# A change to a kernel

A Trainium2 kernel in Tile for eight cores. Each change is traced through the code before it is run; then its result is given, and at the end why.

## The reference

~~~python
import jax, jax.numpy as jnp
from jax import lax
import numpy as np
D_MODEL = 1024
BATCH = 1
SEQ = 512
DEPTH = 1
D_CONV = 512
CONV_GROUPS = 8
CONV_WIDTH = 3
HG_HEADS = 4
HG_KD = 128
HG_VD = 128
D_HG = HG_HEADS * HG_KD
D_MIX = D_CONV + D_HG
D_IN = 3 * D_CONV + 4 * D_HG
CHUNK = 32
PEER_HEADS = 8
N_KEYS = 128
N_EXPERTS = N_KEYS * N_KEYS
D_QUERY = 256
HALF_Q = D_QUERY // 2
PEER_TOPK = 16
TOKEN_BLOCK = 128
EPS = 1e-6
kernel_name = "hymba_conv_hgrn2_peer_block"
def rmsnorm(x, gain):
    x32 = x.astype(jnp.float32)
    y = x32 * lax.rsqrt(jnp.mean(x32 * x32, axis=-1, keepdims=True) + EPS)
    return (y * gain.astype(jnp.float32)).astype(x.dtype)
def group_rmsnorm(x, gain, groups):
    shp = x.shape
    xg = x.reshape(shp[:-1] + (groups, shp[-1] // groups)).astype(jnp.float32)
    y = xg * lax.rsqrt(jnp.mean(xg * xg, axis=-1, keepdims=True) + EPS)
    return (y.reshape(shp) * gain.astype(jnp.float32)).astype(x.dtype)
def short_conv_mixer(c_gate, h, b_gate, conv_w, gain):
    u = c_gate * h
    s = u.shape[1]
    up = jnp.pad(u, ((0, 0), (CONV_WIDTH - 1, 0), (0, 0)))
    y = conv_w[0] * up[:, 0:s]
    for j in range(1, CONV_WIDTH):
        y = y + conv_w[j] * up[:, j:j + s]
    y = b_gate * y
    return group_rmsnorm(y, gain, CONV_GROUPS)
def hgrn2_mixer(q, f_pre, v, g, lb, gain):
    f32 = jnp.float32
    bsz, s, _ = q.shape
    n_chunks = s // CHUNK
    def heads(t):
        return t.reshape(bsz, n_chunks, CHUNK, HG_HEADS, -1).transpose(0, 3, 1, 2, 4)
    qh = heads(jax.nn.silu(q.astype(f32)) * (HG_KD ** -0.5))
    f = lb + (1.0 - lb) * jax.nn.sigmoid(f_pre.astype(f32))
    kh = heads(1.0 - f)
    logf = heads(jnp.log(f))
    vh = heads(v.astype(f32))
    G = jnp.cumsum(logf, axis=3)
    G_last = G[:, :, :, -1:, :]
    q_dec = qh * jnp.exp(G)
    k_dec = kh * jnp.exp(-G)
    causal = jnp.tril(jnp.ones((CHUNK, CHUNK), dtype=bool))
    A = jnp.einsum('bhnck,bhnsk->bhncs', q_dec, k_dec)
    A = jnp.where(causal, A, 0.0)
    o_intra = jnp.einsum('bhncs,bhnsv->bhncv', A, vh)
    k_end = kh * jnp.exp(G_last - G)
    decay = jnp.exp(G_last[:, :, :, 0, :])
    def step(state, xs):
        dec_n, k_n, v_n, q_n = xs
        o_n = jnp.einsum('bhck,bhkv->bhcv', q_n, state)
        state = dec_n[..., None] * state + jnp.einsum('bhck,bhcv->bhkv', k_n, v_n)
        return state, o_n
    state0 = jnp.zeros((bsz, HG_HEADS, HG_KD, HG_VD), f32)
    _, o_inter = lax.scan(step, state0, (jnp.moveaxis(decay, 2, 0), jnp.moveaxis(k_end, 2, 0),
                                         jnp.moveaxis(vh, 2, 0), jnp.moveaxis(q_dec, 2, 0)))
    o = o_intra + jnp.moveaxis(o_inter, 0, 2)
    o = o * lax.rsqrt(jnp.mean(o * o, axis=-1, keepdims=True) + EPS) * gain.astype(f32)
    o = o * jax.nn.silu(heads(g.astype(f32)))
    o = o.transpose(0, 2, 3, 1, 4).reshape(bsz, s, HG_HEADS * HG_VD)
    return o.astype(q.dtype)
def peer_ffn(x, wq, keys, u_tab, v_tab):
    bsz, s, d = x.shape
    t = bsz * s
    xt = x.reshape(t, d)
    q = (xt @ wq).reshape(t, PEER_HEADS, 2, HALF_Q)
    scores = jnp.einsum('thpd,hpnd->thpn', q, keys).astype(jnp.float32)
    s_top, i_top = lax.top_k(scores, PEER_TOPK)
    cand = (s_top[:, :, 0, :, None] + s_top[:, :, 1, None, :]).reshape(t, PEER_HEADS, PEER_TOPK * PEER_TOPK)
    c_score, c_idx = lax.top_k(cand, PEER_TOPK)
    i1 = jnp.take_along_axis(i_top[:, :, 0], c_idx // PEER_TOPK, axis=-1)
    i2 = jnp.take_along_axis(i_top[:, :, 1], c_idx % PEER_TOPK, axis=-1)
    expert = i1 * N_KEYS + i2
    gates = jax.nn.softmax(c_score, axis=-1)
    n_blocks = t // TOKEN_BLOCK
    def block(args):
        xb, eb, gb = args
        u = jnp.take(u_tab, eb, axis=0)
        a = jax.nn.gelu(jnp.einsum('td,thkd->thk', xb, u).astype(jnp.float32), approximate=False)
        w = (gb * a).astype(xb.dtype)
        vv = jnp.take(v_tab, eb, axis=0)
        return jnp.einsum('thk,thkd->td', w, vv)
    y = lax.map(block, (xt.reshape(n_blocks, TOKEN_BLOCK, d),
                        expert.reshape(n_blocks, TOKEN_BLOCK, PEER_HEADS, PEER_TOPK),
                        gates.reshape(n_blocks, TOKEN_BLOCK, PEER_HEADS, PEER_TOPK)))
    return y.reshape(bsz, s, d)
def setup_float32(seed: int = 0) -> dict:
    key = jax.random.key(0)
    ks = jax.random.split(key, 16)
    f32 = jnp.float32
    nrm = lambda k, shp: jax.random.normal(k, shp, f32)
    return {
        "x": nrm(ks[0], (BATCH, SEQ, D_MODEL)),
        "norm_mix": 1.0 + 0.02 * nrm(ks[1], (DEPTH, D_MODEL)),
        "w_in": nrm(ks[2], (DEPTH, D_MODEL, D_IN)) * D_MODEL ** -0.5,
        "conv_w": nrm(ks[3], (DEPTH, CONV_WIDTH, D_CONV)) * CONV_WIDTH ** -0.5,
        "conv_gain": 1.0 + 0.02 * nrm(ks[4], (DEPTH, D_CONV)),
        "hg_lb_logits": 0.1 * nrm(ks[5], (DEPTH + 1, D_HG)),
        "hg_gain": 1.0 + 0.02 * nrm(ks[6], (DEPTH, HG_VD)),
        "w_out": nrm(ks[7], (DEPTH, D_MIX, D_MODEL)) * D_MIX ** -0.5,
        "norm_ffn": 1.0 + 0.02 * nrm(ks[8], (DEPTH, D_MODEL)),
        "peer_wq": nrm(ks[9], (DEPTH, D_MODEL, PEER_HEADS * D_QUERY)) * D_MODEL ** -0.5,
        "peer_keys": nrm(ks[10], (DEPTH, PEER_HEADS, 2, N_KEYS, HALF_Q)) * HALF_Q ** -0.5,
        "peer_u": nrm(ks[11], (DEPTH, N_EXPERTS, D_MODEL)) * D_MODEL ** -0.5,
        "peer_v": nrm(ks[12], (DEPTH, N_EXPERTS, D_MODEL)) * PEER_HEADS ** -0.5,
        "norm_f": 1.0 + 0.02 * nrm(ks[13], (D_MODEL,)),
    }
def reference_float32(x, norm_mix, w_in, conv_w, conv_gain, hg_lb_logits, hg_gain, w_out,
              norm_ffn, peer_wq, peer_keys, peer_u, peer_v, norm_f):
    lb_all = jnp.cumsum(jax.nn.softmax(hg_lb_logits.astype(jnp.float32), axis=0), axis=0)
    splits = [D_CONV, 2 * D_CONV, 3 * D_CONV, 3 * D_CONV + D_HG, 3 * D_CONV + 2 * D_HG, 3 * D_CONV + 3 * D_HG]
    for l in range(DEPTH):
        h = rmsnorm(x, norm_mix[l])
        proj = h @ w_in[l]
        c_gate, hc, b_gate, q, f_pre, v, g = jnp.split(proj, splits, axis=-1)
        conv_out = short_conv_mixer(c_gate, hc, b_gate, conv_w[l], conv_gain[l])
        hg_out = hgrn2_mixer(q, f_pre, v, g, lb_all[l], hg_gain[l])
        mix = jnp.concatenate([conv_out, hg_out], axis=-1)
        x = x + mix @ w_out[l]
        h2 = rmsnorm(x, norm_ffn[l])
        x = x + peer_ffn(h2, peer_wq[l], peer_keys[l], peer_u[l], peer_v[l])
    return rmsnorm(x, norm_f)
_drawn_inputs = setup_float32
def setup_float32(seed=0):
    import zlib
    import numpy as np
    out = dict(_drawn_inputs(seed))
    spreads = {}
    factors = {'conv_gain': 8.456,
     'hg_lb_logits': 5.408,
     'hg_gain': 12.493,
     'norm_ffn': 8.644,
     'norm_f': 7.547}
    for name, (base, spread) in spreads.items():
        noise = np.random.default_rng([zlib.crc32(name.encode()), seed]).standard_normal(out[name].shape)
        drawn = base * np.exp(spread * noise) if base else spread * noise
        out[name] = __import__('jax').numpy.asarray(drawn.astype(out[name].dtype))
    for name, factor in factors.items():
        out[name] = (out[name] * factor).astype(out[name].dtype)
    return out
def setup_inputs():
    return {k: jnp.asarray(v).astype(jnp.bfloat16) for k, v in setup_float32(0).items()}
def reference(**inputs):
    out = reference_float32(**{k: v.astype(jnp.float32) for k, v in inputs.items()})
    return jax.tree.map(lambda v: v.astype(jnp.bfloat16), out)
~~~

## The kernel

This version passes the check below. Parts that the changes do not touch are left out, as marked.

~~~python
from contextlib import ExitStack
from concourse import mybir
import concourse.bass as bass
BF = mybir.dt.bfloat16
F32 = mybir.dt.float32
U32 = mybir.dt.uint32
U16 = mybir.dt.uint16
U8 = mybir.dt.uint8
AF = mybir.ActivationFunctionType
OP = mybir.AluOpType
EPS = 1e-6
G8 = [list(range(8))]
# ... lines 13 to 24 left out
NB = 1
TB = 512 // NB
TO = 64 // NB
# ... lines 28 to 30 left out
NT = TB // 128
NC = TB // 32
GB = 4 // NB
CB = [(0, 1, 16), (1, 1, 8), (2, 2, 5), (4, 4, 3), (8, 8, 1)]
NCAND = sum(na * nb for _, na, nb in CB)
def kernel(tc, ins, outs):
    nc = tc.nc
    with ExitStack() as st:
        body(st, tc, nc, ins, outs)
def body(st, tc, nc, ins, outs):
    cst = st.enter_context(tc.sbuf_pool(name="cst", bufs=1))
    wk = st.enter_context(tc.sbuf_pool(name="wk", bufs=1))
    mstack = ExitStack()
    mp = mstack.enter_context(tc.sbuf_pool(name="mp", bufs=1))
    ps = st.enter_context(tc.psum_pool(name="ps", bufs=1))
    dr = st.enter_context(tc.tile_pool(name="dr", bufs=1, space=bass.MemoryType.DRAM))
    def bank(name, k, dt=F32):
        return ps.tile([128, 512 if dt == F32 else 1024], dt, name=name, tag=f"k{k}", bufs=1)
    def after(later, *earlier):
        for e in earlier:
            tc.add_manual_dep(later.ins, e.ins.name, mybir.DependencyInfo(mybir.DependencyClass.NoSync, mybir.DependencyReason.DATA), reason="order")
        return later
    class InOrder:
        def __init__(self, eng):
            self.eng, self.last = eng, None
        def __getattr__(self, name):
            fn = getattr(self.eng, name)
            def call(*a, **k):
                got = fn(*a, **k)
                if self.last is not None:
                    after(got, self.last)
                self.last = got
                return got
            return call
    ve, ac, pe = InOrder(nc.vector), InOrder(nc.scalar), InOrder(nc.tensor)
    prm = cst.tile([24, 128], BF, name="prm")
# ... lines 67 to 77 stand in the diff
            if red:
                kw["op"] = op
            inc = cc.remote_dma_broadcast_einops(o, i, remote_sem=cc.sems[0], **kw)
            cc.wait_inc(cc.sems[0], inc, acquire=[o], acquire_for_writing=[i] if red else [])
    x_in = ins["x"][0]
    xt = mp.tile([128, 4, 1024], BF, name="xt")
    for t in range(4):
# ... lines 85 to 87 left out
    wt = mp.tile([128, 8, 576], BF, name="wt")
    wr = ins["w_in"][0].rearrange("(k p) c -> p k c", p=128)
    for dst, off, n, idx in ((0, 2048, 128, hid), (256, 512, 64, pid), (320, 2560, 64, pid), (128, 1536, 128, hid),
                             (384, 0, 64, pid), (448, 3072, 64, pid), (512, 1024, 64, pid)):
        nc.sync.dma_start(out=wt[:, :, dst:dst + n], in_=wr[:, :, bass.ds(idx * n + off, n)])
    wq = mp.tile([128, 8, 256], BF, name="wq")
    nc.sync.dma_start(out=wq[:], in_=ins["peer_wq"][0].rearrange("(k p) c -> p k c", p=128))
    kys = mp.tile([128, 2, 128], BF, name="kys")
    nc.sync.dma_start(out=kys[:], in_=ins["peer_keys"][0, 0].rearrange("t n d -> n t d"))
    vs = wk.tile([128, 16, 1024], BF, name="vs")
    u_src = ins["peer_u"][0].rearrange("(i e) d -> e i d", e=128)
    v_src = ins["peer_v"][0].rearrange("(i e) d -> e i d", e=128)
    for c4 in range(2):
        nc.sync.dma_start(out=vs[:, c4 * 4:(c4 + 1) * 4], in_=u_src[:, c4 * 4:(c4 + 1) * 4])
    xown = mp.tile([128, DW], BF, name="xown")
    for d in range(ND):
        nc.sync.dma_start(out=xown[d * TO:(d + 1) * TO, :], in_=x_in[bass.ds(pid * TO, TO), d * DW:(d + 1) * DW])
    wo = mp.tile([128, 8, 1024], BF, name="wo")
    for hf in range(2):
        nc.sync.dma_start(out=wo[hf * 64:(hf + 1) * 64],
# ... lines 108 to 119 stand in the diff
    gp.memset(epst[:], EPS)
    def late_constants():
        ones = cst.tile([128, 64], BF, name="ones")
        gp.memset(ones[:], 1.0)
        rmask = cst.tile([128, 16, 32], F32, name="rmask")
        gp.memset(rmask[:], 1.0)
        gp.memset(rmask[:, :, 0:1], 0.0)
        mask4 = cst.tile([128, 4], BF, name="mask4")
        gp.memset(mask4[:], 1.0)
        gp.affine_select(mask4[:], mask4[:], pattern=[[-32, 4]], compare_op=OP.is_ge, fill=0.0, base=0, channel_multiplier=1)
        gp.affine_select(mask4[:], mask4[:], pattern=[[32, 4]], compare_op=OP.is_ge, fill=0.0, base=31, channel_multiplier=-1)
        cmask = cst.tile([128, 128], BF, name="cmask")
        gp.memset(cmask[:], 1.0)
        gp.affine_select(cmask[:], cmask[:], pattern=[[1, 128]], compare_op=OP.is_ge, fill=0.0, base=0, channel_multiplier=-1)
        for j in range(1, 4):
            gp.affine_select(cmask[:, j * 32:(j + 1) * 32], cmask[:, j * 32:(j + 1) * 32], pattern=[[0, 32]],
                             compare_op=OP.is_ge, fill=0.0, base=-32 * j, channel_multiplier=1)
        pairm = cst.tile([128, ND, TO], F32, name="pairm")
        gp.memset(pairm[:], 0.0)
# ... lines 139 to 148 stand in the diff
    rs = mp.tile([128, NT], F32, name="rs")
    def sumsq(t, lo, hi, eng, acc):
        junk = mp.tile([128, 1024], BF, name="junk", bufs=2)
        if eng is ac:
            ac.activation(junk[:, lo:hi], xt[:, t, lo:hi], AF.Square, accum_out=acc)
        else:
            ve.scalar_tensor_tensor(junk[:, lo:hi], xt[:, t, lo:hi], 1.0, xt[:, t, lo:hi], op0=OP.mult, op1=OP.mult, accum_out=acc)
    sumsq(0, 0, 1024, ac, ss[:, 0:1])
    sumsq(1, 0, 1024, ve, ss[:, 1:2])
    ve.tensor_scalar(rs[:, 0:2], ss[:, 0:2], 1.0 / 1024, EPS, op0=OP.mult, op1=OP.add)
    gp.tensor_tensor(rs[:, 0:2], rs[:, 0:2], mhalf[:, 0:2], op=OP.pow)
# ... lines 160 to 165 stand in the diff
    tps = [bank("tp", k2, BF) for k2 in range(4)]
    def x_transposes(t0):
        for k2 in range(4):
            for kk in range(2):
                for t in (t0, t0 + 1):
                    o0 = kk * 512 + t * 128
                    k = k2 * 2 + kk
                    pe.transpose(tps[k2][:, o0:o0 + 128], xt[:, t, k * 128:(k + 1) * 128], idn[:])
    x_transposes(0)
    ve.tensor_scalar(xt[:, 2], xt[:, 2], rs[:, 2:3], None, op0=OP.mult)
    ve.tensor_scalar(xt[:, 3], xt[:, 3], rs[:, 3:4], None, op0=OP.mult)
    pp = bank("pp", 7, BF)
    pe.transpose(pp[:, 0:24], prm[:], idn[0:24, 0:24])
    prc = cst.tile([128, 24], F32, name="prc")
    ve.tensor_copy(prc[:], pp[:, 0:24])
    lbd = cst.tile([128, 3], F32, name="lbd")
    ve.tensor_sub(lbd[:, 1:2], prc[:, 20:21], prc[:, 21:22])
    ac.activation(lbd[:, 0:1], lbd[:, 1:2], AF.Sigmoid)
    x_transposes(2)
    ones, rmask, mask4, cmask, pairm, pair8 = late_constants()
    dg = cst.tile([64, 3, 64], BF, name="dg")
    for j in range(3):
        gp.tensor_scalar(dg[:, j], idn[0:64, 0:64], prc[0:64, 16 + j:17 + j], None, op0=OP.mult)
    for k in (0, 2, 1, 3, 4, 6, 5, 7):
        src = tps[k // 2][:, k % 2 * 512:(k % 2 + 1) * 512]
        if k in (2, 3, 6):
            ac.activation(ht[:, k], src, AF.Copy, scale=prc[:, k:k + 1])
# ... lines 193 to 204 left out
    def prep_wq(p, k_, eng):
        tp = bank("tq", k_, BF)
        for k in range(8):
            pe.transpose(tp[:, k * 128:(k + 1) * 128], wq[:, k, p * 128:(p + 1) * 128], idn[:])
        evac(eng, wqT[:, p].rearrange("p a b -> p (a b)"), tp[:])
    def prep_ky(k_, eng):
        tp = bank("tky", k_, BF)
        for p in range(2):
            pe.transpose(tp[:, p * 128:(p + 1) * 128], kys[:, p], idn[:])
        evac(eng, kyT[:].rearrange("p a b -> p (a b)"), tp[:, 0:256])
    pms = {}
    def mh_mul(k, k_):
        pm = pms[k] = bank("pm", k_)
        for kk in range(2):
            for p in range(2):
                o0 = kk * 256 + p * 128
                pe.matmul(pm[:, o0:o0 + 128], lhsT=wqT[:, p, k + kk], rhs=kyT[:, p], start=True, stop=True)
    def mh_keep(k, eng):
        evac(eng, mh[:, k:k + 2].rearrange("p a b -> p (a b)"), pms[k][:])
    ut = wk.tile([128, 16, 8, 128], BF, name="ut")
    hold = []
    tus = {}
    def u_turn(i, k_):
        tus[i] = bank("tu", k_, BF)
        for k in range(8):
# ... lines 230 to 235 stand in the diff
            pe.matmul(p[0:m, 0:TB], lhsT=wt[:, k, c0:c0 + m], rhs=ht[:, k], start=(k == 0), stop=(k == 7))
        return p
    pf = proj(0, 128, "pf", 4)
    sf = mp.tile([128, TB], F32, name="sf")
    ac.activation(sf[:], pf[:, 0:TB], AF.Sigmoid)
    ac.preload_act_table_set("natural_log_exp_and_others")
    kh = mp.tile([128, TB], F32, name="kh")
    ve.tensor_scalar(kh[:], sf[:], lbd[:, 2:3], lbd[:, 1:2], op0=OP.mult, op1=OP.add)
# ... lines 244 to 282 stand in the diff
    kvp, kvs = [], []
    for v2 in range(2):
        kv = bank("kv", 2 + v2)
        kvs.append(kv[:, 0:32 * NC].rearrange("p (v n) -> p n v", n=NC))
        ve.memset(kvs[v2][:, 0], 0.0)
        kvp.append(kv)
    for v2 in range(2):
        for t in range(NT):
# ... lines 291 to 352 stand in the diff
    coll(mr[:].rearrange("p r c t -> p r (c t)"), pay[:].rearrange("p s c t -> p s (c t)"), stream="a", rearrange="R p S f -> S p R f")
    prep_wq(1, 1, ve)
# ... lines 355 to 389 stand in the diff
    junk = mp.tile([128, 1024], BF, name="junk", bufs=2)
# ... lines 391 to 398 stand in the diff
    ac.preload_act_table_set("gelu_and_others")
    h2 = mp.tile([128, DW], BF, name="h2")
    ve.tensor_scalar(h2[:], x1[:], r1[:], None, op0=OP.mult)
# ... lines 402 to 407 stand in the diff
                     prc[:, 8:16].rearrange("p (d j) -> p j d", j=NJ).unsqueeze(3).to_broadcast([128, NJ, ND, TO]),
                     op=OP.mult)
    ha = wk.tile([128, 8, 8, TO], BF, name="ha")
    coll(ha[:].rearrange("p r k t -> p r (k t)"), hs[:].rearrange("p k t -> p (k t)"), stream="b", repeat="R p f -> S p R f")
# ... lines 412 to 429 stand in the diff
    gp.iota(iox[:], [[1, 128], [0, 16]], base=0, channel_multiplier=0, allow_small_or_imprecise_dtypes=True)
    R = [dict() for _ in range(GB)]
    def score(g):
        sc = bank("sc", (0, 7, 6, 2)[g])
        hg = w2.tile([128, 8, 8, 16], BF, name="hg", bufs=4)
        (ve if g < 2 else gp).tensor_copy(hg[:], ha[:, :, :, g * 16:(g + 1) * 16].rearrange("p r k t -> p k r t"))
        for k in range(8):
            pe.matmul(sc[:, 0:256], lhsT=hg[:, k].rearrange("p r t -> p (r t)"), rhs=mh[:, k], start=(k == 0), stop=(k == 7))
        R[g]["sc"] = sc
    def route1(g):
        sc = R[g]["sc"]
# ... lines 441 to 508 stand in the diff
        for c in range(3):
            pe.transpose(tp[0:16, c * 128:(c + 1) * 128], lst[:, c], idn[:])
        ls = w2.tile([16, 8, 3, 16], BF, name="ls")
        ac.activation(ls[:].rearrange("k s c t -> k c s t"), tp[0:16, 0:384].rearrange("k (c s t) -> k c s t", c=3, s=8), AF.Copy)
        lr = w2.tile([128, 3, 16], BF, name="lr")
        coll(lr[:].rearrange("p c t -> p (c t)"), ls[:].rearrange("k s c t -> k s (c t)"), stream="l", rearrange="R k S f -> S (R k) f")
        R[g]["lr"] = lr
    def route3(g):
        lr = R[g]["lr"]
        e1 = w2.tile([128, 128, 16], BF, name="e1")
        e2 = w2.tile([128, 128, 16], BF, name="e2")
        shp = [128, 128, 16]
        ve.tensor_tensor(e2[:], iox[:], lr[:, 1].unsqueeze(1).to_broadcast(shp), op=OP.is_equal)
# ... lines 522 to 537 stand in the diff
    ag = w2.tile([128, 16, TB], BF, name="ag", bufs=1)
    def upass(i):
        pu = bank("pu", 4 + i % 2)
        for k in range(8):
# ... lines 542 to 552 stand in the diff
            R[g]["yb"] = w2.tile([128, 1024], BF, name="yb")
        yb = R[g]["yb"]
        py = bank("py", 6 + h)
        for i in range(16):
            pe.matmul(py[:], lhsT=wv[:, i].rearrange("p r t -> p (r t)"),
                      rhs=vs[:, i, h * 512:(h + 1) * 512], start=(i == 0), stop=(i == 15))
        if h == 0:
            ac.activation(yb[:, 0:512], py[:], AF.Copy)
        else:
# ... lines 562 to 607 stand in the diff
~~~

## The check

Each version is built for the chip and then run in the instruction-level simulator with its race detector on. The run must end, and the outputs must be finite and agree with the reference within bounds. A version can fail by a data race, a semaphore race, a deadlock, NaN or inf, wrong values, a read of memory that it has not written, or a refusal by the build. The simulator fills memory that was never written with NaN and refuses most reads of bytes that still belong to an earlier tile. Tile gives a tile its slot at its first write; tiles of one tag take their slots in the order in which the code first writes them, while other ready work may be reordered; a deadlock over slots is found when the kernel is built. The race detector takes semaphore waits and drains, with what follows from them, as order. Queue order serves between TensorE's matmuls and transposes, except in the row-tile case below; on another engine it does not order a compute instruction's write after an earlier compute instruction's read, whatever the distance. It also counts as data races, when nothing orders them, two engines on one PSUM bank and 32-partition quadrant, reads included; two matmuls from different row tiles of one tiling mode into one bank and quadrant; and two Pool instructions in which different Q7 cores both read or both write the same 16 partitions, the cores being counted from each operand's start partition. A wait on an engine's compute instruction covers its earlier compute instructions. Most reads of SBUF or PSUM bytes last written under another tensor's name are refused, padding included.

## Change 1, to the kernel above

~~~diff
--- before.py
+++ after.py
@@ -67,11 +67,7 @@
     ve.memset(prm[:], 0.0)
     ac.dma_start(out=prm[0:8, :], in_=ins["norm_mix"][0].rearrange("(a b) -> a b", b=128))
     ac.dma_start(out=prm[8:16, :], in_=ins["norm_ffn"][0].rearrange("(a b) -> a b", b=128))
-    ac.dma_start(out=prm[16:19, 0:64], in_=ins["conv_w"][0])
-    ac.dma_start(out=prm[19:20, 0:64], in_=ins["conv_gain"][:, :])
     ac.dma_start(out=prm[20:22, :], in_=ins["hg_lb_logits"][:, :])
-    ac.dma_start(out=prm[22:23, 64:128], in_=ins["hg_gain"][:, :])
-    ac.preload_act_table_set("sigmoid_and_others")
     def coll(o, i, op=None, stream=None, **kw):
         red = "reduce" in kw
         with tc.collective(replica_groups=G8, shared_outs=[o], shared_ins=[i] if red else [], sems=1, stream=stream) as cc:
@@ -108,12 +104,15 @@
                           in_=ins["w_out"][0, hf * 512:(hf + 1) * 512].rearrange("(r p) d -> p r d", p=64))
     for c4 in range(2, 4):
         nc.sync.dma_start(out=vs[:, c4 * 4:(c4 + 1) * 4], in_=u_src[:, c4 * 4:(c4 + 1) * 4])
-    gf = cst.tile([128, 128], BF, name="gf")
-    nc.sync.dma_start(out=gf[:], in_=ins["norm_f"].rearrange("(f c) -> f c", f=8).unsqueeze(0).to_broadcast([16, 8, 128]))
+    gf = cst.tile([64, 256], BF, name="gf")
+    nc.sync.dma_start(out=gf[:], in_=ins["norm_f"].rearrange("(f c) -> f c", f=4).unsqueeze(0).to_broadcast([16, 4, 256]))
     gp = InOrder(nc.gpsimd)
     idn = cst.tile([128, 128], BF, name="idn")
     gp.memset(idn[:], 0.0)
     gp.affine_select(idn[:], idn[:], pattern=[[-1, 128]], compare_op=OP.not_equal, fill=1.0, base=0, channel_multiplier=1)
+    gp.dma_start(out=prm[16:19, 0:64], in_=ins["conv_w"][0])
+    gp.dma_start(out=prm[19:20, 0:64], in_=ins["conv_gain"][:, :])
+    gp.dma_start(out=prm[22:23, 64:128], in_=ins["hg_gain"][:, :])
     mhalf = cst.tile([128, 4], F32, name="mhalf")
     gp.memset(mhalf[:], -0.5)
     epst = cst.tile([128, 1], F32, name="epst")
@@ -139,10 +138,10 @@
         for k in range(ND):
             gp.affine_select(pairm[:], pairm[:], pattern=[[0, ND], [-1, TO]], compare_op=OP.not_equal, fill=1.0,
                              base=-TO * k, channel_multiplier=1)
-        pair8 = cst.tile([128, 16, 8], F32, name="pair8")
+        pair8 = cst.tile([64, 16, 4], F32, name="pair8")
         gp.memset(pair8[:], 1.0)
-        gp.affine_select(pair8[:], pair8[:], pattern=[[-8, 16], [0, 8]], compare_op=OP.is_ge, fill=0.0, base=0, channel_multiplier=1)
-        gp.affine_select(pair8[:], pair8[:], pattern=[[8, 16], [0, 8]], compare_op=OP.is_ge, fill=0.0, base=7, channel_multiplier=-1)
+        gp.affine_select(pair8[:], pair8[:], pattern=[[-4, 16], [0, 4]], compare_op=OP.is_ge, fill=0.0, base=0, channel_multiplier=1)
+        gp.affine_select(pair8[:], pair8[:], pattern=[[4, 16], [0, 4]], compare_op=OP.is_ge, fill=0.0, base=3, channel_multiplier=-1)
         return ones, rmask, mask4, cmask, pairm, pair8
     ht = mp.tile([128, 8, TB], BF, name="ht")
     ss = mp.tile([128, NT], F32, name="ss")
@@ -160,6 +159,7 @@
     sumsq(2, 0, 1024, ac, ss[:, 2:3])
     ve.tensor_scalar(xt[:, 0], xt[:, 0], rs[:, 0:1], None, op0=OP.mult)
     sumsq(3, 0, 1024, ac, ss[:, 3:4])
+    ac.preload_act_table_set("sigmoid_and_others")
     ve.tensor_scalar(xt[:, 1], xt[:, 1], rs[:, 1:2], None, op0=OP.mult)
     ve.tensor_scalar(rs[:, 2:4], ss[:, 2:4], 1.0 / 1024, EPS, op0=OP.mult, op1=OP.add)
     gp.tensor_tensor(rs[:, 2:4], rs[:, 2:4], mhalf[:, 0:2], op=OP.pow)
@@ -230,6 +230,9 @@
             pe.transpose(tus[i][:, k * 128:(k + 1) * 128], vs[:, i, k * 128:(k + 1) * 128], idn[:])
     def u_keep(i, eng):
         evac(eng, ut[:, i].rearrange("p a b -> p (a b)"), tus[i][:])
+    def proj_part(p, c0, m, k0, k1):
+        for k in range(k0, k1):
+            pe.matmul(p[0:m, 0:TB], lhsT=wt[:, k, c0:c0 + m], rhs=ht[:, k], start=(k == 0), stop=(k == 7))
     def proj(c0, m, name, tag):
         p = bank(name, tag)
         for k in range(8):
@@ -244,39 +247,41 @@
     lf = mp.tile([128, TB], F32, name="lf")
     ac.activation(lf[:], sf[:], AF.Ln, bias=lbd[:, 0:1], scale=lbd[:, 1:2])
     phv = proj(256, 128, "phv", 7)
+    vT = mp.tile([128, TB], BF, name="vT")
+    ve.tensor_copy(vT[64:128], phv[64:128, 0:TB])
     gc = mp.tile([128, TB], F32, name="gc")
     ve.tensor_tensor_scan(gc[:], rmask[:].rearrange("p a b -> p (a b)")[:, 0:TB], lf[:], 0.0, op0=OP.mult, op1=OP.add)
-    vT = mp.tile([128, TB], BF, name="vT")
-    ac.activation(vT[64:128], phv[64:128, 0:TB], AF.Copy)
-    pq = proj(128, 128, "pq", 5)
+    pq = bank("pq", 5)
+    proj_part(pq, 128, 128, 0, 4)
+    tv = bank("tv", 0, BF)
+    for t in range(NT):
+        pe.transpose(tv[:, t * 64:(t + 1) * 64], vT[64:128, t * 128:(t + 1) * 128], idn[64:128, 64:128])
+    proj_part(pq, 128, 128, 4, 8)
+    vn = mp.tile([128, NT, 64], BF, name="vn")
+    ac.activation(vn[:].rearrange("p a b -> p (a b)"), tv[:, 0:NT * 64], AF.Copy)
     em = mp.tile([128, TB], F32, name="em")
     ac.activation(em[:], gc[:], AF.Exp, scale=-1.0)
     eg = mp.tile([128, TB], F32, name="eg")
     ac.activation(eg[:], gc[:], AF.Exp)
     ac.preload_act_table_set("sigmoid_and_others")
-    tv = bank("tv", 0, BF)
+    vb = mp.tile([128, NT, 4, 64], BF, name="vb")
+    dec = mp.tile([128, 32, NC], F32, name="dec")
+    gp.memset(dec[:, :, 0:1], 0.0)
+    pay = mp.tile([128, 8, 2, TO], BF, name="pay")
+    gp.memset(pay[0:64, :, 1], 0.0)
     for t in range(NT):
-        pe.transpose(tv[:, t * 64:(t + 1) * 64], vT[64:128, t * 128:(t + 1) * 128], idn[64:128, 64:128])
-    vn = mp.tile([128, NT, 64], BF, name="vn")
-    ve.tensor_copy(vn[:].rearrange("p a b -> p (a b)"), tv[:, 0:NT * 64])
-    vb = mp.tile([128, NT, 4, 64], BF, name="vb")
-    for t in range(NT):
-        gp.tensor_tensor(vb[:, t], vn[:, t].unsqueeze(1).to_broadcast([128, 4, 64]),
-                         mask4[:].unsqueeze(2).to_broadcast([128, 4, 64]), op=OP.mult)
+        (ve if t < 2 else gp).tensor_tensor(vb[:, t], vn[:, t].unsqueeze(1).to_broadcast([128, 4, 64]),
+                                            mask4[:].unsqueeze(2).to_broadcast([128, 4, 64]), op=OP.mult)
+    gp.tensor_copy(dec[:, :, 1:NC], eg[:].rearrange("p (n c) -> p n c", c=32)[:, 0:NC - 1, 31:32]
+                   .rearrange("p n o -> p o n").to_broadcast([128, 32, NC - 1]))
     kd = mp.tile([128, TB], BF, name="kd")
     ve.tensor_mul(kd[:], kh[:], em[:])
-    dec = mp.tile([128, 32, NC], F32, name="dec")
-    gp.memset(dec[:, :, 0:1], 0.0)
-    gp.tensor_copy(dec[:, :, 1:NC], eg[:].rearrange("p (n c) -> p n c", c=32)[:, 0:NC - 1, 31:32]
-                   .rearrange("p n o -> p o n").to_broadcast([128, 32, NC - 1]))
-    pcg = proj(384, 128, "pcg", 6)
-    sq = mp.tile([128, TB], F32, name="sq")
-    ac.activation(sq[:], pq[:, 0:TB], AF.Sigmoid)
-    hcv = mp.tile([64, TB], F32, name="hcv")
-    ve.tensor_copy(hcv[:], phv[0:64, 0:TB])
+    pcg = bank("pcg", 6)
+    proj_part(pcg, 384, 128, 0, 5)
     tk = bank("tk", 1, BF)
     for t in range(NT):
         pe.transpose(tk[:, t * 128:(t + 1) * 128], kd[:, t * 128:(t + 1) * 128], idn[:])
+    proj_part(pcg, 384, 128, 5, 8)
     kn = mp.tile([128, NT, 128], BF, name="kn")
     ve.tensor_copy(kn[:].rearrange("p a b -> p (a b)"), tk[:, 0:TB])
     sst = mp.tile([128, 64, NC], BF, name="sst")
@@ -291,62 +296,68 @@
             n = 4 if t < NT - 1 else 3
             pe.matmul(kvs[v2][:, 1 + 4 * t:1 + 4 * t + n], lhsT=kn[:, t], rhs=vb[:, t, 0:n, v2 * 32:(v2 + 1) * 32],
                       start=True, stop=True, skip_group_check=True)
-    uu = mp.tile([64, TB + 2], BF, name="uu")
-    ve.memset(uu[:, 0:2], 0.0)
-    ve.tensor_mul(uu[:, 2:], hcv[:], pcg[0:64, 0:TB])
-    qs = mp.tile([128, TB], F32, name="qs")
-    ve.tensor_mul(qs[:], sq[:], pq[:, 0:TB])
-    qd = mp.tile([128, TB], BF, name="qd")
-    ve.scalar_tensor_tensor(qd[:], qs[:], 128.0 ** -0.5, eg[:], op0=OP.mult, op1=OP.mult)
+    pb = proj(512, 64, "pb", 0)
+    sq = mp.tile([128, TB], F32, name="sq")
+    ac.activation(sq[:], pq[:, 0:TB], AF.Sigmoid)
     sg = mp.tile([128, TB], F32, name="sg")
     ac.activation(sg[64:128], pcg[64:128, 0:TB], AF.Sigmoid)
     ac.preload_act_table_set("natural_log_exp_and_others")
     def state_scan(v2):
         ve.tensor_tensor_scan(sst[:, v2 * 32:(v2 + 1) * 32].rearrange("p v n -> p (v n)"), kvp[v2][:, 0:32 * NC],
                               dec[:].rearrange("p a b -> p (a b)"), 0.0, op0=OP.add, op1=OP.mult)
+    qs = mp.tile([128, TB], F32, name="qs")
+    ve.tensor_mul(qs[:], sq[:], pq[:, 0:TB])
+    qd = mp.tile([128, TB], BF, name="qd")
+    ve.scalar_tensor_tensor(qd[:], qs[:], 128.0 ** -0.5, eg[:], op0=OP.mult, op1=OP.mult)
     state_scan(0)
-    pc = bank("pc", 7)
-    for j in range(3):
-        pe.matmul(pc[0:64, 0:TB], lhsT=dg[:, j], rhs=uu[:, j:j + TB], start=(j == 0), stop=(j == 2))
     pa = bank("pa", 4)
     for t in range(NT):
         pe.matmul(pa[:, t * 128:(t + 1) * 128], lhsT=kd[:, t * 128:(t + 1) * 128],
                   rhs=qd[:, t * 128:(t + 1) * 128], start=True, stop=True)
-    pb = proj(512, 64, "pb", 0)
+    state_scan(1)
     at = mp.tile([128, NT, 128], BF, name="at")
-    state_scan(1)
+    ve.tensor_tensor(at[:], pa[:, 0:TB].rearrange("p (a b) -> p a b", b=128),
+                     cmask[:].unsqueeze(1).to_broadcast([128, NT, 128]), op=OP.mult)
+    prep_wq(0, 1, ac)
+    hcv = mp.tile([64, TB], F32, name="hcv")
+    ac.activation(hcv[:], phv[0:64, 0:TB], AF.Copy)
     bb = mp.tile([64, TB], F32, name="bb")
     ac.activation(bb[:], pb[0:64, 0:TB], AF.Copy)
-    ve.tensor_tensor(at[:], pa[:, 0:TB].rearrange("p (a b) -> p a b", b=128),
-                     cmask[:].unsqueeze(1).to_broadcast([128, NT, 128]), op=OP.mult)
+    uu = mp.tile([64, TB + 2], BF, name="uu")
+    ve.memset(uu[:, 0:2], 0.0)
+    ve.tensor_mul(uu[:, 2:], hcv[:], pcg[0:64, 0:TB])
+    gg = mp.tile([128, TB], F32, name="gg")
+    ve.scalar_tensor_tensor(gg[64:128], pcg[64:128, 0:TB], prc[64:128, 22:23], sg[64:128], op0=OP.mult, op1=OP.mult)
     po = bank("po", 5)
-    for t in range(NT):
+    def out_part(t):
         pe.matmul(po[64:128, t * 128:(t + 1) * 128], lhsT=vn[:, t], rhs=at[:, t], start=True, stop=False)
         for j in range(4):
             n = t * 4 + j
             pe.matmul(po[64:128, n * 32:(n + 1) * 32], lhsT=sst[:, :, n], rhs=qd[:, n * 32:(n + 1) * 32],
                       start=False, stop=(j == 3))
+    out_part(0)
+    out_part(1)
+    pc = bank("pc", 7)
+    for j in range(3):
+        pe.matmul(pc[0:64, 0:TB], lhsT=dg[:, j], rhs=uu[:, j:j + TB], start=(j == 0), stop=(j == 2))
+    out_part(2)
+    out_part(3)
     yy = mp.tile([64, TB], F32, name="yy")
     ve.tensor_mul(yy[:], bb[:], pc[0:64, 0:TB])
-    gg = mp.tile([128, TB], F32, name="gg")
-    ve.scalar_tensor_tensor(gg[64:128], pcg[64:128, 0:TB], prc[64:128, 22:23], sg[64:128], op0=OP.mult, op1=OP.mult)
-    pay = mp.tile([128, 8, 2, TO], BF, name="pay")
-    gp.memset(pay[0:64, :, 1], 0.0)
     y2 = mp.tile([64, TB], BF, name="y2")
     ac.activation(y2[:], yy[:], AF.Square)
-    prep_wq(0, 1, ac)
+    o2 = mp.tile([128, TB], BF, name="o2")
+    ac.activation(o2[64:128], po[64:128, 0:TB], AF.Square)
     psy = bank("psy", 6)
     pe.matmul(psy[0:64, 0:TB], lhsT=ones[0:64], rhs=y2[:], start=True, stop=True)
+    pss = bank("pss", 2)
+    pe.matmul(pss[64:128, 0:TB], lhsT=ones[64:128], rhs=o2[64:128], start=True, stop=True)
     ry = mp.tile([64, TB], F32, name="ry")
     ac.activation(ry[:], psy[0:64, 0:TB], AF.Ln, bias=epst[0:64], scale=1.0 / 64)
     ac.activation(ry[:], ry[:], AF.Exp, scale=-0.5)
-    o2 = mp.tile([128, TB], BF, name="o2")
-    ac.activation(o2[64:128], po[64:128, 0:TB], AF.Square)
     ve.tensor_tensor(pay[64:128, :, 0], gg[64:128].rearrange("p (s t) -> p s t", s=8),
                      po[64:128, 0:TB].rearrange("p (s t) -> p s t", s=8), op=OP.mult)
-    pss = bank("pss", 2)
-    pe.matmul(pss[64:128, 0:TB], lhsT=ones[64:128], rhs=o2[64:128], start=True, stop=True)
-    ac.activation(pay[64:128, :, 1], pss[64:128, 0:TB].rearrange("p (s t) -> p s t", s=8), AF.Copy)
+    ve.tensor_copy(pay[64:128, :, 1], pss[64:128, 0:TB].rearrange("p (s t) -> p s t", s=8))
     ve.scalar_tensor_tensor(pay[0:64, :, 0], yy[:].rearrange("p (s t) -> p s t", s=8), prc[0:64, 19:20],
                             ry[:].rearrange("p (s t) -> p s t", s=8), op0=OP.mult, op1=OP.mult)
     mr = mp.tile([128, 8, 2, TO], BF, name="mr")
@@ -355,35 +366,33 @@
     prep_ky(2, ac)
     u_turn(0, 3)
     u_turn(1, 4)
-    u_keep(0, ac)
-    u_keep(1, ve)
+    u_turn(2, 0)
+    u_keep(1, ac)
+    u_keep(0, ve)
     mh_mul(0, 1)
-    mh_mul(2, 2)
-    mh_keep(0, ve)
-    mh_mul(4, 1)
-    u_turn(2, 0)
-    u_turn(3, 6)
-    u_turn(4, 7)
     s2 = mp.tile([128, 4, TO], F32, name="s2")
     mv = mr[64:128].rearrange("p (h e) c t -> p h e c t", e=2)
     ve.tensor_add(s2[64:128], mv[:, :, 0, 1], mv[:, :, 1, 1])
     ac.activation(s2[64:128], s2[64:128], AF.Ln, bias=epst[64:128], scale=1.0 / 128)
     ac.activation(s2[64:128], s2[64:128], AF.Exp, scale=-0.5)
+    mh_keep(0, ve)
     mx = mp.tile([128, 8, TO], BF, name="mx")
     gp.tensor_copy(mx[0:64], mr[0:64, :, 0])
     for e in range(2):
         ve.tensor_mul(mx[64:128].rearrange("p (h e) t -> p h e t", e=2)[:, :, e], mv[:, :, e, 0], s2[64:128])
+    u_turn(3, 6)
+    u_turn(4, 7)
     px = bank("px", 5)
     for r in range(8):
         for d in range(ND):
             pe.matmul(px[d * TO:(d + 1) * TO, 0:DW], lhsT=mx[:, r], rhs=wo[:, r, d * DW:(d + 1) * DW],
                       start=(r == 0), stop=(r == 7))
+    mh_mul(2, 1)
+    mh_mul(4, 2)
     u_keep(2, ac)
-    mh_mul(6, 0)
-    mh_keep(2, ve)
-    mh_keep(4, ve)
     u_keep(3, ve)
     u_keep(4, ac)
+    mh_keep(2, ve)
     x1 = mp.tile([128, DW], F32, name="x1")
     ve.tensor_add(x1[:], xown[:], px[:, 0:DW])
     s1 = mp.tile([128, 1], F32, name="s1")
@@ -391,8 +400,9 @@
     ac.activation(junk[:, 0:DW], x1[:], AF.Square, accum_out=s1[:])
     pr = bank("pr", 4)
     pe.matmul(pr[:, 0:1], lhsT=pairm[:].rearrange("p a b -> p (a b)"), rhs=s1[:], start=True, stop=True)
-    for i, k_ in ((5, 1), (6, 2), (7, 6)):
-        u_turn(i, k_)
+    mh_mul(6, 0)
+    u_turn(5, 1)
+    mh_keep(4, ve)
     r1 = mp.tile([128, 1], F32, name="r1")
     ac.activation(r1[:], pr[:, 0:1], AF.Ln, bias=epst[:], scale=1.0 / 1024)
     ac.activation(r1[:], r1[:], AF.Exp, scale=-0.5)
@@ -402,6 +412,8 @@
     pt = bank("pt", 3, BF)
     for j in range(NJ):
         pe.transpose(pt[:, j * 128:(j + 1) * 128], h2[:, j * 128:(j + 1) * 128], idn[:])
+    u_turn(6, 2)
+    u_turn(7, 6)
     hs = mp.tile([128, 8, TO], BF, name="hs")
     ve.tensor_tensor(hs[:].rearrange("p (d j) t -> p j d t", j=NJ),
                      pt[:, 0:512].rearrange("p (j d t) -> p j d t", d=ND, j=NJ),
@@ -412,18 +424,15 @@
     xd = dr.tile([TO, 1024], F32, name="xd")
     for d in range(ND):
         nc.sync.dma_start(out=xd[:, d * DW:(d + 1) * DW], in_=x1[d * TO:(d + 1) * TO, :])
-    xf = wk.tile([128, GB, 128], F32, name="xf")
-    nc.sync.dma_start(out=xf[:], in_=xd[:].rearrange("(g t) (f c) -> (t f) g c", g=GB, f=8))
+    xf = wk.tile([64, GB, 256], F32, name="xf")
+    nc.sync.dma_start(out=xf[:], in_=xd[:].rearrange("(g t) (f c) -> (t f) g c", g=GB, f=4))
     mh_keep(6, ac)
     todo = [5, 6, 7]
-    for n, i in enumerate((8, 9, 10, 11, 12, 13, 14, 15, None, None, None)):
-        first = todo.pop(0)
-        u_keep(first, ac if n % 5 in (1, 3) else ve)
+    for n, i in enumerate((8, 9, 10, 11, 12, None, None, None)):
+        u_keep(todo.pop(0), ac if n % 5 in (1, 3) else ve)
         if i is not None:
-            u_turn(i, (1, 2, 6, 7)[(i + 3) % 4] if False else (7, 1, 2, 6)[i % 4])
+            u_turn(i, (7, 1, 2, 6)[i % 4])
             todo.append(i)
-    for c4 in range(4):
-        nc.sync.dma_start(out=vs[:, c4 * 4:(c4 + 1) * 4], in_=v_src[:, c4 * 4:(c4 + 1) * 4])
     mstack.close()
     w2 = st.enter_context(tc.sbuf_pool(name="w2", bufs=2, reuse_waits="tile"))
     iox = w2.tile([128, 128, 16], BF, name="iox", bufs=1)
@@ -441,68 +450,73 @@
         tv = w2.tile([128, 2, 16], F32, name="tv")
         ti = w2.tile([128, 2, 16], U32, name="ti")
         sc2 = w2.tile([128, 2, 128], F32, name="sc2")
-        for p in range(2):
-            s = sc[:, p * 128:(p + 1) * 128]
-            ve.max(tv[:, p, 0:8], s)
-            ve.max_index(ti[:, p, 0:8], tv[:, p, 0:8], s)
-            ve.match_replace(sc2[:, p], tv[:, p, 0:8], s, -3e38)
-            ve.max(tv[:, p, 8:16], sc2[:, p])
-            ve.max_index(ti[:, p, 8:16], tv[:, p, 8:16], sc2[:, p])
+        tf = w2.tile([128, 2, 16], F32, name="tf")
         cd = w2.tile([128, NCAND], F32, name="cd")
         code = w2.tile([128, NCAND, 2], U16, name="code")
+        m16 = w2.tile([128, 16], F32, name="m16")
+        cd2 = w2.tile([128, NCAND], F32, name="cd2")
+        nm = w2.tile([128, 1], F32, name="nm")
+        th = w2.tile([128, NCAND], F32, name="th")
+        R[g].update(cd=cd, code=code, m16=m16, th=th, nm=nm)
+        s = [sc[:, p * 128:(p + 1) * 128] for p in range(2)]
+        for p in range(2):
+            yield ve.max(tv[:, p, 0:8], s[p])
+        for p in range(2):
+            yield ve.match_replace(sc2[:, p], tv[:, p, 0:8], s[p], -3e38)
+            yield ve.max_index(ti[:, p, 0:8], tv[:, p, 0:8], s[p])
+        for p in range(2):
+            yield ve.max(tv[:, p, 8:16], sc2[:, p])
         o0 = 0
         for a0, na, nb in CB:
             n = na * nb
             shp = [128, na, nb]
             ca = tv[:, 0, a0:a0 + na].unsqueeze(2).to_broadcast(shp)
             cb_ = tv[:, 1, 0:nb].unsqueeze(1).to_broadcast(shp)
-            ve.tensor_tensor(cd[:, o0:o0 + n].rearrange("p (a b) -> p a b", b=nb), ca, cb_, op=OP.add)
+            yield ve.tensor_tensor(cd[:, o0:o0 + n].rearrange("p (a b) -> p a b", b=nb), ca, cb_, op=OP.add)
             o0 += n
-        m16 = w2.tile([128, 16], F32, name="m16")
-        cd2 = w2.tile([128, NCAND], F32, name="cd2")
-        ve.max(m16[:, 0:8], cd[:])
-        nm = w2.tile([128, 1], F32, name="nm")
-        ve.tensor_scalar(nm[:], m16[:, 0:1], -0.5, None, op0=OP.mult)
-        th = w2.tile([128, NCAND], F32, name="th")
-        R[g]["tanh"] = (th, cd, nm)
-        ve.match_replace(cd2[:], m16[:, 0:8], cd[:], -3e38)
-        ve.max(m16[:, 8:16], cd2[:])
-        tf = w2.tile([128, 2, 16], F32, name="tf")
-        ve.tensor_scalar(tf[:, 0], ti[:, 0], 256.0, None, op0=OP.mult)
-        ve.tensor_copy(tf[:, 1], ti[:, 1])
+        yield ve.max_index(ti[:, 0, 8:16], tv[:, 0, 8:16], sc2[:, 0])
+        yield ve.max(m16[:, 0:8], cd[:])
+        yield ve.max_index(ti[:, 1, 8:16], tv[:, 1, 8:16], sc2[:, 1])
+        yield ve.tensor_scalar(nm[:], m16[:, 0:1], -0.5, None, op0=OP.mult)
+        yield ve.match_replace(cd2[:], m16[:, 0:8], cd[:], -3e38)
+        yield ve.tensor_scalar(tf[:, 0], ti[:, 0], 256.0, None, op0=OP.mult)
+        yield ve.tensor_copy(tf[:, 1], ti[:, 1])
+        yield ve.max(m16[:, 8:16], cd2[:])
         o0 = 0
         for a0, na, nb in CB:
             n = na * nb
             shp = [128, na, nb]
             ia = tf[:, 0, a0:a0 + na].unsqueeze(2).to_broadcast(shp)
             ib = tf[:, 1, 0:nb].unsqueeze(1).to_broadcast(shp)
-            ve.tensor_tensor(code[:, o0:o0 + n, 0].rearrange("p (a b) -> p a b", b=nb), ia, ib, op=OP.add)
+            yield ve.tensor_tensor(code[:, o0:o0 + n, 0].rearrange("p (a b) -> p a b", b=nb), ia, ib, op=OP.add)
             o0 += n
-        R[g].update(cd=cd, code=code, m16=m16, th=th)
     def route_tanh(g):
-        th, cd, nm = R[g]["tanh"]
-        ac.activation(th[:], cd[:], AF.Tanh, bias=nm[:], scale=0.5)
+        ac.activation(R[g]["th"][:], R[g]["cd"][:], AF.Tanh, bias=R[g]["nm"][:], scale=0.5)
     def route2(g):
         cd, code, m16, th = (R[g][n] for n in ("cd", "code", "m16", "th"))
         dn = w2.tile([128, NCAND], F32, name="dn")
-        ve.tensor_scalar(dn[:], th[:], -1.0, 1.0, op0=OP.mult, op1=OP.add)
-        ve.reciprocal(dn[:], dn[:])
-        ve.scalar_tensor_tensor(th[:], th[:], 1.0, dn[:], op0=OP.add, op1=OP.mult)
         zz = w2.tile([128, 1], F32, name="zz")
-        ve.scalar_tensor_tensor(code[:, :, 1].bitcast(BF), cd[:], m16[:, 15:16], th[:], op0=OP.is_ge, op1=OP.mult, accum_out=zz[:])
-        ve.reciprocal(zz[:], zz[:])
-        cf = code[:].rearrange("p a b -> p (a b)").bitcast(F32)
         sel = w2.tile([128, 16], F32, name="sel")
         cf2 = w2.tile([128, NCAND], F32, name="cf2")
-        ve.max(sel[:, 0:8], cf)
-        ve.match_replace(cf2[:], sel[:, 0:8], cf, 0.0)
-        ve.max(sel[:, 8:16], cf2[:])
         lst = w2.tile([128, 3, 16], BF, name="lst")
+        R[g]["lst"] = lst
+        yield ve.tensor_scalar(dn[:], th[:], -1.0, 1.0, op0=OP.mult, op1=OP.add)
+        yield ve.reciprocal(dn[:], dn[:])
+        yield ve.scalar_tensor_tensor(th[:], th[:], 1.0, dn[:], op0=OP.add, op1=OP.mult)
+        yield ve.scalar_tensor_tensor(code[:, :, 1].bitcast(BF), cd[:], m16[:, 15:16], th[:], op0=OP.is_ge, op1=OP.mult, accum_out=zz[:])
+        cf = code[:].rearrange("p a b -> p (a b)").bitcast(F32)
+        yield ve.max(sel[:, 0:8], cf)
+        yield ve.reciprocal(zz[:], zz[:])
+        yield ve.match_replace(cf2[:], sel[:, 0:8], cf, 0.0)
+        yield ve.max(sel[:, 8:16], cf2[:])
         sb8 = sel[:].bitcast(U8).rearrange("p (k c) -> p k c", c=4)
-        ve.tensor_copy(lst[:, 0], sb8[:, :, 1])
-        ve.tensor_copy(lst[:, 1], sb8[:, :, 0])
-        ve.tensor_scalar(lst[:, 2], sel[:].bitcast(BF).rearrange("p (k c) -> p k c", c=2)[:, :, 1], zz[:], None, op0=OP.mult)
-        R[g]["lst"] = lst
+        yield ve.tensor_copy(lst[:, 0], sb8[:, :, 1])
+        yield ve.tensor_copy(lst[:, 1], sb8[:, :, 0])
+        yield ve.tensor_scalar(lst[:, 2], sel[:].bitcast(BF).rearrange("p (k c) -> p k c", c=2)[:, :, 1], zz[:], None, op0=OP.mult)
+    def weave(*gens):
+        gens = list(gens)
+        while gens:
+            gens = [x for x in gens if next(x, None) is not None]
     def send_list(g):
         lst = R[g]["lst"]
         tp = bank("tl", 1, BF)
@@ -522,16 +536,19 @@
         ve.tensor_tensor(e1[:], iox[:], lr[:, 0].unsqueeze(1).to_broadcast(shp), op=OP.is_equal)
         (nc.gpsimd if g < 2 else ve).tensor_tensor(e1[:], e1[:], lr[:, 2].unsqueeze(1).to_broadcast(shp), op=OP.mult)
         R[g]["e"] = (e1, e2)
-    def weights(g):
+    def weights(g, t4):
         e1, e2 = R[g]["e"]
-        wtl = w2.tile([128, 8, 16, 16], BF, name="wtl")
-        for t4 in range(4):
-            pw = bank("pw", 3 if t4 % 2 else 0)
-            for tt in range(4):
-                t = t4 * 4 + tt
-                pe.matmul(pw[:, tt * 128:(tt + 1) * 128], lhsT=e2[:, :, t], rhs=e1[:, :, t], start=True, stop=True)
-            ac.activation(wtl[:].rearrange("p s i t -> p (s i) t")[:, :, t4 * 4:(t4 + 1) * 4].rearrange("p i t -> p t i"),
-                          pw[:].rearrange("p (t i) -> p t i", t=4), AF.Copy)
+        if t4 == 0:
+            R[g]["wtl"] = w2.tile([128, 8, 16, 16], BF, name="wtl")
+        wtl = R[g]["wtl"]
+        pw = bank("pw", 3 if t4 % 2 else 0)
+        for tt in range(4):
+            t = t4 * 4 + tt
+            pe.matmul(pw[:, tt * 128:(tt + 1) * 128], lhsT=e2[:, :, t], rhs=e1[:, :, t], start=True, stop=True)
+        ac.activation(wtl[:].rearrange("p s i t -> p (s i) t")[:, :, t4 * 4:(t4 + 1) * 4].rearrange("p i t -> p t i"),
+                      pw[:].rearrange("p (t i) -> p t i", t=4), AF.Copy)
+        if t4 < 3:
+            return
         wr_ = w2.tile([128, 8, 16, 16], BF, name="wr_", bufs=4)
         coll(wr_[:].rearrange("p r i t -> p r (i t)"), wtl[:].rearrange("p s i t -> p s (i t)"), stream="w", rearrange="R p S f -> S p R f")
         R[g]["w"] = wr_
@@ -542,11 +559,11 @@
             pe.matmul(pu[:, 0:TB].rearrange("p (g r t) -> p g r t", g=GB, r=8), lhsT=ut[:, i, k],
                       rhs=ha[:, :, k].rearrange("p r (g t) -> p g r t", g=GB), start=(k == 0), stop=(k == 7))
         ac.activation(ag[:, i], pu[:, 0:TB], AF.Gelu)
-    def weigh(g):
-        wv = w2.tile([128, 16, 8, 16], BF, name="wv")
-        ve.tensor_tensor(wv[:], ag[:, :, g * 128:(g + 1) * 128].rearrange("p i (r t) -> p i r t", r=8),
-                         R[g]["w"][:].rearrange("p r i t -> p i r t"), op=OP.mult)
-        R[g]["wv"] = wv
+    def weigh(g, lo, hi):
+        if lo == 0:
+            R[g]["wv"] = w2.tile([128, 16, 8, 16], BF, name="wv")
+        ve.tensor_tensor(R[g]["wv"][:, lo:hi], ag[:, lo:hi, g * 128:(g + 1) * 128].rearrange("p i (r t) -> p i r t", r=8),
+                         R[g]["w"][:, :, lo:hi].rearrange("p r i t -> p i r t"), op=OP.mult)
     def vpass(g, h):
         wv = R[g]["wv"]
         if h == 0:
@@ -562,46 +579,83 @@
             ve.tensor_copy(yb[:, 512:768], py[:, 0:256])
             ac.activation(yb[:, 768:], py[:, 256:], AF.Copy)
     def reduce_(g):
-        yr = w2.tile([128, 128], BF, name="yr")
-        coll(yr[:], R[g]["yb"][:], op=OP.add, stream=f"r{g % 2}", reduce="R (S p) (f c) -> S (p f) c", sizes={"S": 8, "f": 8})
+        yr = w2.tile([64, 256], BF, name="yr")
+        coll(yr[:], R[g]["yb"][:], op=OP.add, stream=f"r{g % 2}", reduce="R (S p) (f c) -> S (p f) c", sizes={"S": 8, "f": 4})
         R[g]["yr"] = yr
     def final(g):
-        xo = w2.tile([128, 128], F32, name="xo")
+        xo = w2.tile([64, 256], F32, name="xo")
         ve.tensor_add(xo[:], xf[:, g], R[g]["yr"][:])
-        jk = w2.tile([128, 128], F32, name="jk")
-        sx = w2.tile([128, 1], F32, name="sx")
+        jk = w2.tile([64, 256], F32, name="jk")
+        sx = w2.tile([64, 1], F32, name="sx")
         ve.scalar_tensor_tensor(jk[:], xo[:], 1.0, xo[:], op0=OP.mult, op1=OP.mult, accum_out=sx[:])
         pr = bank("pr", 1)
-        pe.matmul(pr[:, 0:1], lhsT=pair8[:].rearrange("p a b -> p (a b)"), rhs=sx[:], start=True, stop=True)
-        rx = w2.tile([128, 1], F32, name="rx")
-        ve.tensor_scalar(rx[:], pr[:, 0:1], 1.0 / 1024, EPS, op0=OP.mult, op1=OP.add)
-        nc.gpsimd.tensor_tensor(rx[:], rx[:], mhalf[:, 0:1], op=OP.pow)
-        of = w2.tile([128, 128], BF, name="of")
+        pe.matmul(pr[0:64, 0:1], lhsT=pair8[:].rearrange("p a b -> p (a b)"), rhs=sx[:], start=True, stop=True)
+        rx = w2.tile([64, 1], F32, name="rx")
+        ac.activation(rx[:], pr[0:64, 0:1], AF.Ln, bias=epst[0:64], scale=1.0 / 1024)
+        ac.activation(rx[:], rx[:], AF.Exp, scale=-0.5)
+        of = w2.tile([64, 256], BF, name="of")
         ve.scalar_tensor_tensor(of[:], xo[:], rx[:], gf[:], op0=OP.mult, op1=OP.mult)
-        oa = w2.tile([128, 8, 128], BF, name="oa")
+        oa = w2.tile([64, 8, 256], BF, name="oa")
         coll(oa[:], of[:], stream=f"g{g % 2}", repeat="R p f -> S p R f")
         dst = outs[0][0].rearrange("(r j) d -> r (j d)", r=8)[:, g * 16384:(g + 1) * 16384]
-        nc.sync.dma_start(out=dst.rearrange("r (p c) -> p r c", p=128), in_=oa[:])
+        nc.sync.dma_start(out=dst.rearrange("r (p c) -> p r c", p=64), in_=oa[:])
     u = iter(range(16))
     def us(n):
         for _ in range(n):
             upass(next(u))
-    score(0); score(1); score(2); score(3)
-    us(1); route1(0); route_tanh(0); us(2); route1(1); route_tanh(1); route2(0); us(3); send_list(0); route1(2); route_tanh(2)
-    route2(1); us(2); send_list(1); route3(0); route1(3); us(2); route_tanh(3); route2(2); us(1); send_list(2); us(1)
-    weights(0); route3(1); route2(3); us(2); send_list(3); us(1); weights(1); us(1); route3(2)
-    weigh(0); route3(3)
+    score(0)
+    score(1)
+    ve.tensor_copy(vs[:].rearrange("p (c i) d -> p c i d", i=4)[:, :, 0, 0:1], ha[:, 0, 0:4, 0:1])
+    for c4 in range(3):
+        nc.sync.dma_start(out=vs[:, c4 * 4:(c4 + 1) * 4], in_=v_src[:, c4 * 4:(c4 + 1) * 4])
+    u_turn(13, 1)
+    u_keep(13, ac)
+    us(1)
+    weave(route1(0), route1(1))
+    u_turn(14, 1)
+    u_keep(14, ac)
+    score(2)
+    score(3)
+    us(1)
+    u_turn(15, 1)
+    u_keep(15, ac)
+    nc.sync.dma_start(out=vs[:, 12:16], in_=v_src[:, 12:16])
+    route_tanh(0)
+    route_tanh(1)
+    weave(route2(0), route2(1))
+    us(1)
+    send_list(0)
+    send_list(1)
+    us(2)
+    weave(route1(2), route1(3))
+    route_tanh(2)
+    route_tanh(3)
+    route3(0)
+    us(3)
+    weave(route2(2), route2(3))
+    send_list(2)
+    send_list(3)
+    us(1)
+    route3(1)
+    weights(0, 0); weights(0, 1); us(1); weights(0, 2); weights(0, 3); us(2)
+    route3(2)
+    weights(1, 0); weights(1, 1); us(1); weights(1, 2); weights(1, 3); us(1)
+    route3(3)
+    weigh(0, 0, 8)
+    weights(2, 0); weights(2, 1); us(1); weights(2, 2); weights(2, 3); us(1)
+    weights(3, 0); weights(3, 1)
+    weigh(0, 8, 16)
+    ac.preload_act_table_set("natural_log_exp_and_others")
     for g in range(GB):
         vpass(g, 0)
         if g == 0:
-            weights(2); weigh(1)
+            weights(3, 2); weights(3, 3)
+            weigh(1, 0, 16)
         if g >= 2:
             final(g - 2)
         vpass(g, 1)
         reduce_(g)
-        if g == 0:
-            weights(3); weigh(2)
-        if g == 1:
-            weigh(3)
+        if g < 2:
+            weigh(g + 2, 0, 16)
     final(GB - 2)
     final(GB - 1)
~~~

### Trace

1. Hunks in order.
 - `prm` rows 16:19, 19:20 and 22:23 move from `ac` DMAs to `gp` DMAs, and the sigmoid preload moves after `sumsq(3)`.
 - `gf` becomes [64,256] and `pair8` [64,16,4].
 - `proj_part` is added; `pq` (k5) interleaves with `tv` (k0), and `pcg` (k6) with `tk` (k1).
 - `vb` is split over `ve` and `gp`. The `pb`, `sq`, `hcv`, `uu`, `gg`, `po`, `pc`, `psy` and `pss` blocks are reordered.
 - `mh_mul`, `mh_keep`, `u_turn` and `u_keep` are reordered with new tags, and the u loop stops at 12.
 - `xf` becomes [64,4,256]. The `v_src` loads move behind a `ve.tensor_copy` into `vs`.
 - `route1` and `route2` become generators driven by `weave`. `weights` and `weigh` are split.
 - `final` and `reduce_` use 64 partitions, and `rx` moves to Ln/Exp on `ac`. A new schedule closes the diff.

2. `prm`: `ve.memset(prm[:], 0.0)` covers every byte. The DMAs then write rows 0:8, 8:16, 20:22 and, from `gp`, 16:19, 19:20 and 22:23. `pe.transpose(pp[:, 0:24], prm[:], ...)` comes after all of them in the trace, so the reader gets its waits from the same tile. No cast is involved. The rows are all there.

3. Activation tables: `sumsq` uses `Square` before the moved preload. The Trainium skill's ScalarE page says the cheap functions appear as filler and a load is placed before any activation needing one. At the end, `ac.preload_act_table_set("natural_log_exp_and_others")` comes before the loop, so Gelu must be over. The `us` counts are 1+1+1+2+3+1+1+2+1+1+1+1 = 16. All 16 `upass` calls precede it, and `next(u)` never runs dry.

4. 64-partition shapes.
 - `gf`: 16×4 = 64 partitions of 256.
 - `xd` `"(g t) (f c) -> (t f) g c"`, f=4: t steps 1024 and f steps 256, so they merge into 64 partitions.
 - `yr`: `yb` is [128,1024], S=8 leaves 16 tokens, and (p f) = 64, c = 256.
 - `pair8` keeps p−4a ≥ 0 and 3−p+4a ≥ 0, so groups of four partitions share a token; the matmul writes `pr[0:64, 0:1]`.
 - `dst` `"r (p c)"`, p=64: 16384/64 = 256, and p·256 = t·1024+f·256, the same layout.
 - `rx` is exp(−0.5·ln(sum/1024+eps)) with `epst[0:64]` written early. These agree.

5. Front-half banks. `proj_part(pq, …, 0, 4)` then `4, 8` starts at k=0 and stops at k=7; the transposes between go to bank 0. `pcg` runs 0..5 and 5..8 around `tk` in bank 1. Could PE stall in a ring? `tv` needs `vT` (`ve`, from `phv`). `tk` needs `kd`, which needs `em` from `ac`, after `vn`, which needs only `tv`. On `ve`, `vb[0:2]` precede `kd` and need `vn` and `mask4`. No item needs later PE work, so the chain moves forward. `pb` (k0) follows the `vn` read of `tv`.

6. Middle banks. `po` (k5) follows `sq` and `qs`, the readers of `pq`. `pc` (k7) needs `uu`, which needs `hcv`, the last reader of `phv`. `psy` (k6) follows `uu`, `gg` and `sg` reading `pcg`. `pss` (k2) follows `state_scan(0)`. `prep_wq(0,1)` follows the `kn` read of `tk`. `out_part(t)` keeps start/stop groups as before, and `pc` between them sits in another bank. `pay[0:64, :, 1]` is set to zero on `gp`; the other three quarters are each written before `coll`.

7. u and mh tags, each new user after the old one's keep:
 - k1: `prep_wq(1)`, mh0, mh2, tu5, tu9. `mh_keep(0)` precedes `mh_mul(2,1)`, and `mh_keep(2)` precedes `u_turn(5,1)`.
 - k2: `prep_ky`, mh4, tu6, tu10; `mh_keep(4)` precedes `u_turn(6,2)`.
 - k0: pb, tu2, mh6; `u_keep(2)` precedes.
 - Loop: n=0 keeps 5 and turns 8 (k7); n=1 keeps 6 and turns 9 (k1, tu5 kept); n=4 keeps 9 and turns 12 (k7, tu8 kept at n=3); n=7 keeps 12. `todo` holds 3+5 = 8 items for 8 trips.
 - `score` uses banks 0, 7, 6, 2, left by mh6, tu12, tu11, tu10, all kept.
 - Turns 13, 14 and 15 reuse k1, each kept before the next, then `tl`.

8. `vs`: the copy writes element 0 of slots 0, 4, 8 and 12. Does that spoil U rows still wanted? Slots 0..12 were transposed before it; only 13, 14 and 15 remain and are not touched. DMAs of chunks 0..2 reload slots 0..11, and `vs[:, 12:16]` is reloaded after `u_turn(15, 1)`, covering the spoiled slot 12. All are accesses to one tile, so the PE reads are waited for. `ut[:, 13..15]` is filled before `upass(13)`.

9. `weave`: each `yield` hands back an instruction that `after(got, ...)` already dereferences, so it is not None; an ended generator yields None and drops out. Order inside `route1`: both halves of `tv` are written before the `cd` adds, both `ti` halves before `tf`, and `m16[:, 0:8]` before `nm` and `cd2`. `R[g]` is filled on the first `next`. `route2` needs `m16[:, 8:16]` and `th`, both earlier. The pairs (0,1) then (2,3) fit the two slots: `cd`, `code` and `th` of 0 and 1 are last read in `weave(route2(0), route2(1))`, before `route1(2)`.

10. Slots of `lr` (two). lr0 and lr1 are received first, then `route3(0)`, `send_list(2)`, `send_list(3)`, and only then `route3(1)`. So lr3 is written, in code order, before lr1's readers. Is that a cycle? lr3 waits for `route3(1)`. Those `ve` operations wait on `route2(3)`, `iox`, lr1 and the second `e1`/`e2` slots. The Pool multiply goes through raw `nc.gpsimd`, outside `InOrder`. Nothing there needs lr3, first met in `route3(3)`. Within the tag, order stays 0, 1, 2, 3, and the ready `route3(1)` may run past the held collective. Every core behaves alike. There is no printed edge that closes a ring, though how the builder places a held collective is not shown.

11. Other slots. `e1`/`e2`: `route3(2)` follows `weights(0, 3)` and `route3(3)` follows `weights(1, 3)`. `wv`: `weigh(2)` follows `vpass(0, 1)` and `weigh(3)` follows `vpass(1, 1)`. `weigh(0, 0, 8)` has `ag` 0..7 ready, and the second half follows the last `us`. `wtl` has its collective only at t4=3. `yr` of g=2 follows `final(0)`.

12. Space: `w2` grows 2·(256+512+512+256+2048) = 7168 bytes and `xf` 2048. Summing the printed tiles, with wk taken generously, gives about 191 KiB against about 208 KiB usable, well clear. Pool's compute operands all start at partition 0, so the Q7 cores match.

13. Nothing certain was found. The riskiest new access is the lr3 receive ahead of `route3(1)`; it is closed by `ve.tensor_tensor(e2[:], iox[:], lr[:, 1]...)` needing only lr1. The `vs` overwrite comes next, closed by `vs[:, 12:16]` reloading after `u_turn(15, 1)`. The forecast is that the version passes; a slot deadlock at the build is the main remaining risk.

Verdict before the run: it passes the check (chance of passing: 77 in 100).

### Result

The version passed the check.

## Why change 1 passed

A near version gave wrong values:

~~~text
AssertionError: relative error 7.522404e-01 > 2e-2
assert 0.752240434994664 < 0.02
~~~

From that version to this one:

~~~diff
--- before.py
+++ after.py
@@ -607,5 +607,5 @@
     score(1)
     ve.tensor_copy(vs[:].rearrange("p (c i) d -> p c i d", i=4)[:, :, 0, 0:1], ha[:, 0, 0:4, 0:1])
-    for c4 in range(4):
+    for c4 in range(3):
         nc.sync.dma_start(out=vs[:, c4 * 4:(c4 + 1) * 4], in_=v_src[:, c4 * 4:(c4 + 1) * 4])
     u_turn(13, 1)
@@ -620,4 +620,5 @@
     u_turn(15, 1)
     u_keep(15, ac)
+    nc.sync.dma_start(out=vs[:, 12:16], in_=v_src[:, 12:16])
     route_tanh(0)
     route_tanh(1)
~~~

The place where the near version broke is the deferred load of `v_src` into `vs`, which still holds U. The loop now turns slots 8 to 12 before `mstack.close()`, so slots 13, 14 and 15 are transposed by `u_turn(13, 1)`, `u_turn(14, 1)` and `u_turn(15, 1)` only after the first V loads in the code. `for c4 in range(3)` loads slots 0 to 11, all already transposed. Slots 12 to 15 are loaded by `nc.sync.dma_start(out=vs[:, 12:16], in_=v_src[:, 12:16])`, written after `u_turn(15, 1)`.

The near version ran `range(4)`, so the fourth DMA put V into slots 12 to 15 before those three turns. Tile makes a read wait for the write that precedes it in the code, so the turns read V, properly ordered. `ut[:, 13]` to `ut[:, 15]` then held V, and `upass` used V in place of U for three of 16 slots. Everything stayed finite, initialised and ordered, which fits the message: only "relative error 7.522404e-01 > 2e-2". Slot 12 had been turned earlier and was unharmed.

The deciding rule is Tile's: program order sets which data each read gets, and dependency tracking preserves that order even when it is the wrong one.

On a chip. No chip run of this version is shown, and a pass in the simulator leaves that open.

The trace in hindsight. The forecast was right. Step 8 decided it: it listed slots 13, 14 and 15 as the only rows still to be transposed and found the last chunk reloaded after `u_turn(15, 1)`. Step 13 ranked that place second, behind the `lr` slots, though the near version broke exactly there.

Step 13 is false in "needing only lr1": the quoted line also reads `iox` and needs an `e2` slot, as step 10 had noted. Recounted: the `us` counts sum to 16, the loop keeps eight turns, and `w2` grows by 7168 bytes.

Step 10 left open how a held collective is placed; the pass settles that no slot deadlock arises in this build. Step 12's total of about 191 KiB rested partly on a generous guess for tiles not printed; the build found room.

To carry over. When a buffer is reloaded in place and some reads of its old contents are moved later, list which slots each reload covers and check that every old-data read of those slots stands before it in the code; tracked dependencies will faithfully order a wrong sequence.
